# Two transformer layers, delta-rule then softmax attention, over 384 tokens

A Trainium2 kernel in Tile, and a series of changes to it. Each change is traced through the code, then its result is given.

Python coroutines under `Sched` claim an engine with `yield "P"`, `"A"`, `"V"`, `"G"` or `"Q"`, take buffers from `Slots`, and emit instructions in the order of a simulated timeline; the framework derives the waits between engines from the tile accesses. Weights stream through DMA, are split by `t_split` into float32r high and low parts, and each product is three matmuls into a PSUM bank. The eight banks form two groups, three in `self.pj` and five in `self.bk`. `main` runs the delta layer, its feed-forward part, the softmax attention and a second feed-forward part, and `tm` does each output projection. Beside them `t_ada` loads modulation weights and `t_mod` consumes them two buffers at a time.

## The inputs

The reference program's inputs, by name, type and shape:

~~~text
x_prompt: float32 [1, 128, 1024]
x_sample: float32 [1, 256, 1024]
state_delta: float32 [1, 1, 2, 8, 128, 128]
cache_k: float32 [1, 1, 128, 4, 64]
cache_v: float32 [1, 1, 128, 4, 64]
c: float32 [1, 1024]
c_ctx: float32 [1024]
w_ada: float32 [2, 1024, 6144]
b_ada: float32 [2, 6144]
norm_g: float32 [2, 4, 1024]
dn_w_in: float32 [1, 1024, 4128]
dn_conv_w: float32 [1, 3, 3072]
dn_a_log: float32 [1, 2, 8]
dn_dt_bias: float32 [1, 2, 8]
dn_onorm_g: float32 [1, 128]
dn_w_out: float32 [1, 1024, 1024]
at_w_qkv: float32 [1, 1024, 1536]
at_sink: float32 [1, 16]
at_w_o: float32 [1, 1024, 1024]
ffn_w_up: float32 [2, 1024, 5632]
ffn_conv_w: float32 [2, 3, 5632]
ffn_conv_b: float32 [2, 5632]
ffn_w_down: float32 [2, 2816, 1024]
~~~

## The kernel

This version passes the check below. Parts that the changes do not touch are left out, as marked.

~~~python
import math
from collections import deque
from contextlib import ExitStack
import numpy as np
import concourse.bass as bass
import concourse.bacc as bacc
import concourse.tile as tile
from concourse import mybir
from concourse.bass_utils import run_bass_kernel_spmd
F32 = mybir.dt.float32
F32R = mybir.dt.float32r
BF16 = mybir.dt.bfloat16
AF = mybir.ActivationFunctionType
ALU = mybir.AluOpType
D = 1024
KD = 8
NTOK = 384
FF = 2816
KF = 22
H = 8
EPS = 1e-6
NEG = -1.0e30
DKS = 128.0 ** -0.5
STREAMS = ((0, 128), (128, 384))
HALF = (slice(0, 512), slice(512, 1024))
KB = 4
EARLYZ = 4
DN_TILES = ([(h, w) for h in range(KB) for w in range(3)] + [(h, 3) for h in range(EARLYZ)]
            + [(h, w) for h in range(KB, H) for w in range(3)] + [(h, 3) for h in range(EARLYZ, H)])
RB = 3
WB = 4
NB = 3
GOALS = (10, 16, 22)
FILL = ((10, 11, 12), (16, 17, 18), (22, 23))
NVF = 2
TAIL = 3
HOP = 0.07
HOPP = 0.21
MMS = 1
DL1 = 0.25
DL2 = 1.6
DMIN = 0.06
DBW = 360.0
DQ = 0.47
SV = 0.0
ZD = 1
NE = 2
CM = 0
CS = 2
SA = 0.0
SG = 0.08
TABLES = (AF.Silu, AF.Sigmoid, AF.Exp)
GR = 1
GROUPS = ((0, 1), (1, 2), (2, 4), (4, 6), (6, 8))
NP = 5
NFIRST = 6
WINDOW = 4096 / 1200
SAME = dict(P=0.0, A=SA, V=SV, G=SG, Q=0.0)
class Event:
    def __init__(self):
        self.time, self.waiters = None, []
# ... lines 62 to 65 left out
class Task:
    def __init__(self, gen, prio):
        self.gen, self.urgency, self.ready, self.last, self.req = gen, prio, 0.0, None, None
        self.done = Event()
    @property
    def prio(self):
        return self.urgency() if callable(self.urgency) else self.urgency
class Sched:
    def __init__(self):
# ... lines 75 to 77 left out
        self.work = {}
    def spawn(self, gen, prio):
        t = Task(gen, prio)
        self.acts.append(lambda end: self._begin(t, end))
        return t.done
    def set(self, ev):
        self.acts.append(lambda end: self._set(ev, end))
    def put(self, slots, *items):
        for i in items:
            self.acts.append(lambda end, i=i: self._put(slots, i, end))
# ... lines 88 to 95 left out
    def dma(self, nbytes):
        self.use("Q", DQ)
        beg = max(self.start + self.cost + DL1, self.bw)
        self.bw = beg + max(DMIN, nbytes / (DBW * 1e3))
        ev = Event()
        ev.time = self.bw + DL2
        return ev
# ... lines 103 to 111 left out
    def _put(self, slots, item, time):
        slots.items.append((item, time))
        slots.waiters.sort(key=lambda w: w[0].prio)
        while slots.waiters and len(slots.items) >= slots.waiters[0][1]:
            t, n = slots.waiters.pop(0)
            self.runnable.append((t, self._take(t, slots, n)))
# ... lines 118 to 121 left out
    def _advance(self, t, val):
        granted = self.eng is not None
        while True:
# ... lines 125 to 151 left out
            if isinstance(req, Event):
                if req.time is None:
                    req.waiters.append(t)
                    return
                t.ready = max(t.ready, req.time + HOP)
            else:
                slots, n = req
                if len(slots.items) < n or any(w[0].prio <= t.prio for w in slots.waiters):
                    slots.waiters.append((t, n))
                    return
                val = self._take(t, slots, n)
    BIAS = dict(P=0.0, A=0.05, V=0.0, G=0.5, Q=0.0)
# ... lines 164 to 187 left out
    def __init__(self, sched, letter, eng):
        self.sched, self.letter, self.eng, self.table = sched, letter, eng, None
# ... lines 190 to 207 left out
class Net:
    def __init__(self, ctx, tc, ins, outs):
# ... lines 210 to 214 left out
        self.cp = ctx.enter_context(tc.tile_pool(name="const", bufs=1))
        ps = ctx.enter_context(tc.tile_pool(name="ps", bufs=1, space=bass.MemoryType.PSUM))
        self.dp = ctx.enter_context(tc.tile_pool(name="dram", bufs=1, space=bass.MemoryType.DRAM))
        banks = [ps.tile([128, 512], F32, name=f"bank{n}") for n in range(8)]
        self.pj, self.bk = Slots(banks[:3]), Slots(banks[3:])
        self.lent, self.once = [], []
        self.firsts = deque()
        c = self.const
        self.x = c("x", [128, 3, D])
        self.hhi = c("hhi", [128, KD, NTOK], F32R)
        self.hlo = c("hlo", [128, KD, NTOK], F32R)
        self.raws = Slots([c(f"raw{n}", [128, 1024]) for n in range(RB)])
        self.ws = Slots([tuple(c(f"w{p}{n}", [128, 1024], F32R) for p in ("hi", "lo")) for n in range(WB)])
        self.loaded, self.wready = Slots(), Slots()
        self.junk = c("junk", [128, 512], BF16)
        self.stat = [[c(f"stat{b}{q}", [128, 5]) for q in range(2)] for b in range(3)]
    def const(self, name, shape, dtype=F32):
        return self.cp.tile(shape, dtype, name=name)
    def mm(self, out, lhsT, rhs, share=1, **kw):
        self.nc.tensor.matmul(out, lhsT, rhs, **kw)
        n, k, m = math.prod(rhs.shape[1:]), lhsT.shape[0], math.prod(lhsT.shape[1:])
        if rhs.dtype == F32R:
            cost = max(0.114, n / 2400 + 0.0133) if k == 128 else n / 2400 + 0.093
        elif "tile_position" in kw:
            cost = n / 2400
        elif k == 128 and m == 128:
            cost = 2 * max(0.112, 2 * n / 2400 + 0.003)
        else:
            cost = max(0.05, 4 * n / 2400 * (0.5 if k <= 64 or m <= 64 else 1.0))
        self.pe(cost / share, (-(-k // 32), -(-m // 32)))
# ... lines 245 to 252 left out
    def dma(self, out, src):
        ev = self.s.dma(4 * math.prod(out.shape))
        self.nc.sync.dma_start(out=out, in_=src)
        return ev
# ... lines 257 to 270 left out
    def t_split(self):
        for _ in range(self.nw):
# ... lines 273 to 279 left out
            self.s.put(self.wready, w)
    def back(self, slots, item):
        if not any(item is o for o in self.once):
            self.s.put(slots, item)
# ... lines 284 to 288 left out
    def t_tile(self, m, done):
# ... lines 290 to 302 left out
        self.s.set(done)
    def lend(self, *halves):
        self.once += halves
        self.s.put(self.ada, *halves)
    def split(self, src, hi, lo):
        yield "A"
        self.A.activation(hi, src, AF.Copy)
# ... lines 310 to 363 left out
    def t_start(self):
        i, c = self.i, self.const
        yield "V"
        self.V.memset(self.ones, 1.0)
        self.sc = c("sc", [128, KD, 32])
        self.mhalf, self.phalf, self.zero1 = c("mhalf", [128, 4]), c("phalf", [128, 4]), c("zero1", [32, 1])
        for t, v in ((self.sc, 0.0), (self.mhalf, -0.5), (self.phalf, 0.5), (self.zero1, 1.0), (self.zero1[0:16], 0.0)):
            self.V.memset(t, v)
        csil, self.ident = c("csil", [128, 2, KD]), c("ident", [128, 128])
        self.cols, self.sel = c("cols", [128, 3, KD]), c("sel", [128, 2])
        self.cw_dn, self.cw_ff = c("cw_dn", [128, 24, 3]), c("cw_ff", [128, 2, 2 * KF, 4])
        yield "Q"
        ev = self.dma(csil, i["c_both"])
        self.load_x()
        self.s.set(self.loadedx)
        self.dma(self.ident, i["k_ident"])
        for n, tiles in enumerate((2, 0, 2, 0, 2, 0, 0, 0)):
            raw = yield self.slabs, 1
            yield "Q"
            self.s.put(self.adaful, (raw, self.dma(raw, i["w_ada0"][n])))
            if n == 0:
                yield "Q"
                self.dma(self.cols, i["cols0"])
                self.dma(self.sel, i["k_sel"])
                self.s.spawn(self.t_silu(csil, ev), 0)
                self.s.spawn(self.t_split(), self.split_prio)
            yield from self.load_tiles(tiles)
        yield "Q"
        al = c("al", [128, 2, 16])
        ev = self.dma(self.tri, i["k_tri"])
        self.dma(al[:, 0, :], i["dn_a_log"].partition_broadcast(128))
        self.al = al, self.dma(al[:, 1, :], i["dn_dt_bias"].partition_broadcast(128))
        self.dma(self.cw_dn, i["dn_conv_w"])
        self.s.spawn(self.t_load(), 6)
        yield ev
        self.s.set(self.trio)
        yield "Q"
        self.dma(self.cw_ff, i["ffn_conv"])
        self.s.spawn(self.t_ada(), 9)
    def t_silu(self, csil, ev):
        yield ev
        yield "A"
        self.A.activation(self.sc[:, :, 0:2].rearrange("p k s -> p s k"), csil, AF.Silu)
        self.s.set(self.csilu)
    def split_prio(self):
        return 6 if len(self.wready.items) > 1 else 2
    def load_x(self):
        self.dma(self.x[:, 0, :], self.i["x_prompt"])
        self.xev = self.dma(self.x[:, 1:3, :], self.i["x_sample"].rearrange("(b p) d -> p b d", p=128))
    def t_ada(self):
        for l, n, half in self.msrc:
            raw = yield self.ada, 1
            yield "Q"
            self.s.put(self.adaful, (raw, self.dma(raw, self.i["w_ada"][l, n, half])))
    def mod_prio(self):
        return 0 if not self.started else 9 if self.mod_count < self.mod_goal or self.filling else 20
    def t_mod(self):
        self.mdram = [self.dp.tile([4, 2, 6 * D], F32, name=f"mdram{l}") for l in range(2)]
        self.adram = [[self.dp.tile([2, D], F32, name=f"adram{l}{q}") for q in range(2)] for l in range(2)]
        self.gdram = [[self.dp.tile([2, D], F32, name=f"gdram{l}{q}") for q in range(2)] for l in range(2)]
        self.abs = [self.const(f"ab{n}", [32, 128]) for n in range(2)]
        yield self.csilu
        for g in range(len(GROUPS)):
            yield from self.mod_first(g)
        for raw in self.ada0:
            self.s.put(self.ada, raw)
        for l in range(2):
            wrote = []
            for n in range(4 if l == 0 else 0, 12):
                self.mod_count = 12 * l + n
                fill = [f for f in range(3) if self.mod_count in FILL[f]]
                raws = yield self.adaful, 2
                for _, ev in raws:
# ... lines 437 to 560 left out
    def rstd(self, t, evs=(None, None)):
        if evs[0]:
            yield evs[0]
        yield "V"
        self.V.tensor_scalar(t[:, 4:5], t[:, 0:1], 1.0 / D, EPS, op0=ALU.mult, op1=ALU.add)
        if evs[1]:
            yield evs[1]
        yield "V"
        self.V.scalar_tensor_tensor(t[:, 2:3], t[:, 1:2], 1.0 / D, t[:, 4:5], op0=ALU.mult, op1=ALU.add)
        yield "G"
        self.power(t[:, 3:4], t[:, 2:3], self.mhalf)
# ... lines 572 to 576 left out
    def t_acc(self, b, hf, bank, c):
        sq = self.s.spawn(self.t_square(bank, self.stat[b][0][:, hf:hf + 1]), 1 + 0.1 * b)
        self.s.spawn(self.t_gated(b, hf, bank, c, sq), 1 + 0.1 * b)
        c["sq"][b][hf] = sq
# ... lines 581 to 586 left out
        self.s.set(c["y"][b][hf])
        yield sq
        self.s.put(self.bk if hf == 0 else self.pj, bank)
    def t_block(self, b, c):
        t, prio = self.stat[b], 1 + 0.1 * b
        yield from self.rstd(t[0], c["sq"][b])
        yield self.xev
        evs = [self.s.spawn(self.t_half(b, hf, c), prio) for hf in range(2)]
        if c["nxt"] is None:
            for e in evs:
                yield e
            return
        qs = [self.s.spawn(self.t_quarter(b, g, c), prio) for g in range(2)]
        yield from self.rstd(t[1], c["sq2"][b])
        yield "V"
        self.V.tensor_scalar(c["diags"][b], self.ident, t[1][:, 3:4], None, op0=ALU.mult)
        self.s.set(c["diag"][b])
        for e in qs:
            yield e
        self.s.set(c["ready"][b])
# ... lines 607 to 627 left out
    def t_quarter(self, b, g, c):
# ... lines 629 to 644 left out
        tok = slice(b * 128, (b + 1) * 128)
        hi, lo = self.hhi[:, 4 * g:4 * g + 4, tok], self.hlo[:, 4 * g:4 * g + 4, tok]
        yield "A"
        self.A.activation(hi, pv, AF.Copy)
        yield "V"
        self.V.tensor_tensor(lo, pv, hi.bitcast(F32), op=ALU.subtract)
        self.s.put(self.bk, bank)
        self.s.set(c["rg"][b][g])
    def t_first(self, b):
        t = self.stat[b][1]
        yield self.xev
        for hf, e in enumerate("AV"):
            yield e
            if e == "A":
                self.square(self.x[:, b, HALF[hf]], t[:, hf:hf + 1])
            else:
                x = self.x[:, b, HALF[hf]]
# ... lines 662 to 696 left out
    def hslices(self):
        return [(self.hhi[:, k, :], self.hlo[:, k, :]) for k in range(KD)]
    def t_act(self, act, ready, plan, uses, full):
        seen = set()
        for pieces in plan:
            for k, _ in pieces:
# ... lines 703 to 711 left out
                if k in self.spare:
                    self.lend(self.spare.pop(k))
    def tm(self, act, ready, plan, l, w, tail, nxt, hook=None):
        uses = {}
        for pieces in plan:
            for k, _ in pieces:
                uses[k] = uses.get(k, 0) + 1
        full = {k: Event() for k in uses}
        self.s.spawn(self.t_act(act, ready, plan, uses, full), 3)
        left = {hf: sum(h == hf for t in plan for _, h in t) for hf in range(2)}
        grid = lambda n: [[Event() for _ in range(n)] for _ in range(3)]
        ctx = dict(nxt=nxt, rg=grid(2), sq=grid(2), y=grid(2), sq2=grid(2), xa=grid(2), diag=[Event() for _ in range(3)], ready=[Event() for _ in range(3)])
        total = dict(left)
        acc = {}
        def piece(b, k, hf, wt, j, first, last):
            hi, lo = wt
            ah, al = full[k].val
            t, c = slice(b * 128, (b + 1) * 128), HALF[j]
            o = acc[hf][b]
            self.mm(o, ah[:, t], hi[:, c], start=first, stop=False)
            self.mm(o, ah[:, t], lo[:, c], start=False, stop=False)
            self.mm(o, al[:, t], hi[:, c], start=False, stop=last)
        held = []
        for n, pieces in enumerate(plan):
            if n == (len(plan) // 2 if hook else 0):
                pool = hook() if hook else self.pool
                if hook:
                    pool = yield from pool
                ctx["gate"] = pool.tile([128, 2, D], F32, name="gate"), Event()
                self.s.spawn(self.t_rows(self.gates[l, w], self.gdram[l][w], *ctx["gate"]), 3)
                if nxt is not None:
                    ctx["arow"] = pool.tile([128, 2, D], F32, name="arow"), Event()
                    ctx["diags"] = [pool.tile([128, 128], F32, name=f"diag{b}") for b in range(3)]
                    ctx["shift"] = [pool.tile([128, n], F32R, name=f"shift{n}{m}") for m, n in enumerate((128, 128, 16))], Event()
                    self.s.spawn(self.t_shift(self.AB[nxt], *ctx["shift"]), 3)
                    self.s.spawn(self.t_rows(self.AB[nxt], self.adram[nxt[0]][nxt[1]], *ctx["arow"]), 3)
            wt = yield self.wready, 1
            for k, _ in pieces:
                yield full[k]
            if n >= len(plan) - tail:
                held.append((wt, pieces))
                continue
            for j, (k, hf) in enumerate(pieces):
                if hf not in acc:
                    acc[hf] = yield (self.bk if hf == 0 else self.pj), 3
                for b in range(3):
                    yield "P"
                    piece(b, k, hf, wt, j, left[hf] == total[hf], left[hf] == 1)
                left[hf] -= 1
                uses[k] -= 1
                if not uses[k] and k < self.recycle:
                    self.s.put(self.ahs, full[k].val)
            self.s.put(self.ws, wt)
        base = dict(left)
        if nxt is not None:
            self.boundary = Event()
        for hf in range(2):
            if not left[hf]:
# ... lines 770 to 772 left out
        for b in range(3):
            for hf in range(2):
                for wt, pieces in held:
                    for j, (k, h) in enumerate(pieces):
                        if h == hf:
                            yield "P"
                            piece(b, k, hf, wt, j, False, left[hf] == 1)
                            left[hf] -= 1
                    if b == 2 and hf == max(h for _, h in pieces):
                        self.s.put(self.ws, wt)
                if base[hf]:
                    left[hf] = base[hf]
                    self.t_acc(b, hf, acc[hf][b], ctx)
            evs.append(self.s.spawn(self.t_block(b, ctx), 1 + b * 0.1))
        if nxt is not None:
            self.nearly = NE
            self.s.spawn(self.fm_first(NE, [([r[g] for r in ctx["rg"]], range(4 * g, 4 * g + 4), slice(0, NTOK)) for g in range(2)]), 10)
            self.s.set(self.fill[2 * l + w])
            evs.append(self.filled[2 * l + w])
        for e in evs:
            yield e
# ... lines 794 to 796 left out
    def ffn(self, l, nxt):
        tc = self.tc
        with tc.tile_pool(name=f"ffn{l}", bufs=1) as pool:
            self.pool = pool
            g = pool.tile([128, KF, NTOK], F32, name="g")
            u = pool.tile([128, 4, 512], F32, name="u")
            us = [Slots([u[:, 2 * h + n, :NTOK] for n in range(2)]) for h in range(2)]
            self.t512 = Slots([pool.tile([128, 512], F32, name=f"y{n}") for n in range(6)])
            self.ahs = Slots([tuple(pool.tile([128, NTOK], F32R, name=f"a{p}{n}") for p in "hl") for n in range(2)])
            self.recycle = KF - 1
            ready = [[Event()] for _ in range(KF)]
            for t in range(KF):
                if l == 0 and t == 10:
                    self.mod_goal = GOALS[1]
                first = Event()
                for h in range(2):
                    bank = yield from self.fm()
                    self.s.spawn(self.t_up(l, t, h, bank, us, g, first, ready[t][0]), 4)
            self.s.put(self.ahs, *self.hslices())
            if l == 0:
                self.lend(*[pool.tile([128, 4, 512], F32, name=f"adb{n}") for n in range(2)])
                self.s.spawn(self.t_lend([e for r in ready for e in r], u), 20)
                self.spare[5] = g.rearrange("p k t -> p (k t)")[:, :2048].rearrange("p (j c) -> p j c", j=4)
            yield from self.tm(g, ready, [[(k, 0), (k, 1)] for k in range(KF)], l, 1, TAIL, nxt)
# ... lines 821 to 840 left out
    def t_gates(self, bank, pool):
# ... lines 842 to 855 left out
        self.beta = pool.tile([128, 3, 16], F32, name="beta")
        x, y, z, z2, q, g, x0 = (pool.tile([128, 3, 16], F32, name=f"g{n}") for n in range(7))
# ... lines 858 to 888 left out
        self.gd = self.dp.tile([8, 2, NTOK], F32, name="gcdram")
        evs = [self.s.spawn(self.t_grow(gv, grow, d), 1) for d in range(2)]
        self.gc, tot, self.egc, self.negc, self.ekl, self.etot = (
            pool.tile([128, 3, 16], F32, name=f"gc{n}") for n in range(6))
# ... lines 893 to 924 left out
    def workspace(self, n):
        w = self.scratch(1056 * n, 12, 32)
        return dict(w=w, Z=w[:, 0:6], W=w[:, 6:12], V1=self.scratch(1056 * n + 384, 6, 32), V2=self.scratch(1056 * n + 576, 3, 32),
                    T=self.scratch(1056 * n + 672, 3, 64), V3=self.scratch(1056 * n + 864, 3, 64))
    def delta(self, pool, nxt):
        tc, i, s = self.tc, self.i, self.s
        with ExitStack() as late:
            inner = ExitStack()
            hp = inner.enter_context(tc.tile_pool(name="dn2", bufs=1))
            t = lambda n, shape, dt=F32: hp.tile(shape, dt, name=n)
            self.maskt, self.mask16 = t("maskt", [128, 2, 128]), t("mask16", [128, 6, 32])
            self.og = t("og", [128, 1])
            self.vfs = Slots([t(f"vf{n}", [128, NTOK]) for n in range(NVF)])
            self.dms = Slots([t(f"dm{n}", [128, 2, NTOK]) for n in range(2)])
            heads = [dict(S=t(f"S{n}", [128, 2, 2, 128]), kq=t(f"kq{n}", [128, 2, NTOK]), kt=t(f"kt{n}", [128, 3, 128]),
                          vs=t(f"vs{n}", [128, 3, 128]), ss=t(f"ss{n}", [128, 2, 3]), se=t(f"se{n}", [128, 2, 3]),
                          rc=t(f"rc{n}", [128, 2, 3]), sk=t(f"sk{n}", [128, 3]), rq=t(f"rq{n}", [128, 3]),
                          cc=t(f"cc{n}", [128, 3, 2, 3])) for n in range(KB)]
            self.hslots = Slots(heads)
            nqs = [dict(N=t(f"N{n}", [128, 6, 128]), Q=t(f"Q{n}", [128, 6, 128]), Y=t(f"Y{n}", [128, 6, 128]),
                        zeroed=Event(), nd=self.dp.tile([99072], F32, name=f"nd{n}"), zd=self.dp.tile([24576], F32, name=f"zd{n}"))
                   for n in range(NB)]
            self.nqs = Slots(nqs)
            self.sol = Slots([{n: t(n, [48, 16, 16]) for n in ("X", "inv", "tmp")}])
            works = [self.workspace(n) for n in range(2)]
            self.works = Slots(works)
            self.mains = Slots([dict(X=self.scratch(2304, 6, 128).rearrange("p (s d) t -> p s d t", s=3), Xc=t("Xc", [128, 2, 2, 128]),
                                     R=t("R", [128, 2, 128]), sn=t("sn", [128, 2, 128]))])
            self.norms = Slots([dict(osb=t(f"osb{n}", [128, 3, 128]), **{k: t(f"{k}{n}", [128, 3]) for k in ("so", "rt", "rs")})
                                for n in range(2)])
            self.odone = odone = [[Event()] for _ in range(H)]
            self.gateh, self.written = set(), set()
            s.spawn(self.t_zero(nqs, works), 8)
            hs, chains = {}, []
            for h, which in DN_TILES:
                if which == 3 and h >= EARLYZ:
                    self.mod_goal = GOALS[0]
                if which == 0:
                    hs[h] = yield self.hslots, 1
                    hs[h]["ev"] = [Event() for _ in range(3)]
                    s.spawn(self.t_state(h, hs[h]), 5)
                bank = yield from self.fm()
                if which == 3:
                    s.spawn(self.t_z(h, bank, odone[h][0]), 4)
                else:
                    s.spawn(self.t_in(h, which, bank, hs[h]), 4)
                    if which == 2:
                        chains.append(s.spawn(self.t_chain(h, hs[h]), 1 + 0.1 * h))
            def hook():
                for e in chains + [o[0] for o in odone]:
                    yield e
                inner.close()
                pp = late.enter_context(tc.tile_pool(name="dn3", bufs=1))
                self.t512 = Slots([pp.tile([128, 512], F32, name=f"y{n}") for n in range(6)])
                yield "Q"
                self.load_x()
                self.lend(*[pp.tile([128, 4, 512], F32, name=f"adb{n}") for n in range(4)])
                return pp
            self.ahs, self.recycle = Slots(self.hslices()), 0
            plan = [[(2 * j, hf), (2 * j + 1, hf)] for hf in (1, 0) for j in range(4)]
            yield from self.tm(self.oact, odone, plan, 0, 0, min(TAIL, 3), nxt, hook)
    def t_zero(self, nqs, works):
        i = self.i
        yield "Q"
        self.dma(self.og, i["dn_onorm_g"])
        self.dma(self.maskt, i["k_maskt"])
        self.dma(self.mask16, i["k_mask16"])
        for nq in nqs:
            yield "G"
            self.G.memset(nq["Y"], 0.0)
            yield "Q"
            ev = self.dma(nq["zd"].rearrange("(p r) -> p r", p=128), nq["Y"].rearrange("p a b -> p (a b)")[:, :192])
            yield ev
            self.s.set(nq["zeroed"])
        yield "G"
        for w in works:
            self.G.memset(w["T"][0:32, :, 32:64], 0.0)
            self.G.memset(w["T"][96:128, :, 0:32], 0.0)
# ... lines 1003 to 1066 left out
    def t_chain(self, h, t):
# ... lines 1068 to 1093 left out
        N, Q, Y = nq["N"], nq["Q"], nq["Y"]
# ... lines 1095 to 1188 left out
        yield "V"
        V.scalar_tensor_tensor(o["rs"], o["rs"], DKS, t["rq"], op0=ALU.mult, op1=ALU.mult)
        for b in range(3):
            V.tensor_scalar(osb[:, b, :], osb[:, b, :], o["rs"][:, b:b + 1], None, op0=ALU.mult)
# ... lines 1193 to 1205 left out
                A.activation(self.oact[:, h, :], bank[:, :NTOK], AF.Copy, scale=self.og)
            else:
                V.tensor_scalar(self.oact[:, h, :], bank[:, :NTOK], self.og, None, op0=ALU.mult)
        s.put(self.bk, bank)
        s.put(self.norms, o)
        yield xc0
        s.put(self.hslots, t)
    def t_main_back(self, ev, m):
        yield ev
        self.s.put(self.mains, m)
    def t_copy(self, out, src, bank):
        yield "V"
        self.V.tensor_copy(out, src)
    def t_context(self, h, t, Xc, px, sn, held, copied):
        yield "A"
        for d in range(2):
            self.A.activation(Xc[:, 0, d, :], px[:, 0, d, :], AF.Copy, scale=t["cc"][:, 2, d, 0:1])
        yield copied
        self.s.put(self.bk, held)
        bank = yield self.bk, 1
        yield "P"
        for d in range(2):
            self.mm(bank[:, d * 128:(d + 1) * 128], t["kt"][:, 0, :], Xc[:, 0, d, :], start=True, stop=True)
        yield "A"
        self.A.copy(sn, bank[:, :256].rearrange("p (d t) -> p d t", d=2))
# ... lines 1231 to 1234 left out
    def t_inverse(self, h, N, Y, nq):
        s, G, V, A = self.s, self.G, self.V, self.A
        nd, zd = nq["nd"], nq["zd"]
        full = lambda a: a.rearrange("(p r) -> p r", p=6)[:, :16384].rearrange("p (j i) -> j p i", i=128)
        yield from self.load(full(nd), N)
        w = yield self.sol, 1
# ... lines 1241 to 1295 left out
        s.put(self.bk, bank)
        placed = s.spawn(self.t_place(w, Y), prio)
        jobs = ((0, q4[0], q4[1]), (1, q4[3], q4[2]), (0, q4[2], q4[3]), (1, q4[1], q4[0]))
        bank = yield self.bk, 1
        pv = bank[:, :96].rearrange("p (a b) -> p a b", a=3)
        yield "P"
        for p in range(3):
            for d, a, b in jobs:
                self.mm(pv[b, p, :], N[a, 3 * d + p, b], Ts(d, a, p), share=4, start=True, stop=True)
        yield "A"
        A.copy(V2, pv)
        s.put(self.bk, bank)
        banks = yield self.bk, 2
        pt, py = (bank[:, :96].rearrange("p (a b) -> p a b", a=3) for bank in banks)
        yield "P"
        for p in range(3):
            for d, a, b in jobs[:2]:
                self.mm(pt[b, p, :], Ys(d, b, p), V2[b, p, :], share=2, start=True, stop=True)
        for p in range(3):
            for d, a, b in jobs:
                self.mm(py[a, p, :], V2[b, p, :], Ys(d, b, p), share=4, start=True, stop=True)
        yield "V"
        V.tensor_copy(T[q4[1], :, 0:32], pt[q4[1]])
        V.tensor_copy(T[q4[2], :, 32:64], pt[q4[2]])
        s.put(self.bk, banks[0])
        out = s.spawn(self.t_off(jobs, Y, yd, py, banks[1]), prio)
        yield placed
        jobs = tuple((d, slice(64 * d, 64 * d + 64), slice(64 - 64 * d, 128 - 64 * d)) for d in range(2))
        bank = yield self.bk, 1
        pv = bank[:, :192].rearrange("p (a b) -> p a b", a=3)
        yield "P"
        for p in range(3):
            for d, a, b in jobs:
                self.mm(pv[b, p, :], N[a, 3 * d + p, b], T[a, p, :], share=2, start=True, stop=True)
        yield "A"
# ... lines 1331 to 1333 left out
        bank = yield self.bk, 1
        py = bank[:, :192].rearrange("p (a b) -> p a b", a=3)
        yield "P"
        for p in range(3):
            for d, a, b in jobs:
                self.mm(py[a, p, :], V3[b, p, :], Y[b, 3 - 3 * d + p, b], share=2, start=True, stop=True)
        for d, a, b in jobs:
            yield "AV"
            self.copy(Y[a, yd(d), b], py[a])
        s.put(self.bk, bank)
        s.put(self.works, w)
    def t_place(self, w, Y):
# ... lines 1346 to 1349 left out
        for m in range(4):
            r = slice(32 * m, 32 * m + 32)
            yield "AG"
            self.copy(Y[r, :, r], w["w"][r, 3:9])
    def t_off(self, jobs, Y, yd, py, bank):
        for d, a, b in jobs:
            yield "AV"
            self.copy(Y[a, yd(d), b], py[a])
        self.s.put(self.bk, bank)
    def attention(self, nxt):
        tc, i, s = self.tc, self.i, self.s
        with tc.tile_pool(name="at", bufs=1) as pool:
            self.pool = pool
            t = lambda n, shape, dt=F32: pool.tile(shape, dt, name=n)
            self.oact = t("o", [128, KD, NTOK])
            self.amask, self.rope = t("amask", [128, 2, 384]), t("rope", [128, 2, 256])
            self.kT, self.kcT, self.kn = t("kT", [128, 2, NTOK]), t("kcT", [128, 2, 128]), t("kn", [128, 256])
            self.vt = t("vt", [128, 4, 256])
            kc, self.sink = t("kc", [128, 256]), t("sink", [128, 8, 2])
            self.xss = Slots([t(f"xs{n}", [128, NTOK]) for n in range(2)])
            self.sws = Slots([(t(f"sw{n}", [128, 256]), t(f"rc{n}", [128, 256])) for n in range(2)])
            qs = t("q", [128, 4, 512])
            self.qs = Slots([qs[:, n, :NTOK] for n in range(4)])
            ps = t("P", [128, NP * 768])
            self.Ps = Slots([dict(P=ps[:, 768 * n:768 * (n + 1)].rearrange("p (h k) -> p h k", h=2),
                                  **{k: t(f"{k}{n}", [128, 2]) for k in ("m2", "nm", "l2", "es")}) for n in range(NP)])
            self.PTs = Slots([t(f"PT{n}", [128, 384]) for n in range(4)])
            self.t512 = Slots([t(f"y{n}", [128, 512]) for n in range(6)])
            yield "Q"
            e1 = self.dma(kc, i["cache_k"])
            self.dma(self.rope, i["k_rope"])
            self.dma(self.amask, i["k_amask"])
            self.dma(self.vt[:, 3, :], i["cache_v"])
            self.inev = self.dma(self.sink, i["at_sink"].partition_broadcast(128))
            kev, done = [Event() for _ in range(3)] + [self.inev], []
            for u in range(2):
                bank = yield from self.fm()
                kev.append(s.spawn(self.t_key(u, bank), 2))
            kev.append(s.spawn(self.t_cache(kc, e1), 3))
            yield from self.query(0, kev, done)
            ws = []
            for _ in range(2):
                w = yield self.wready, 1
                ws.append(w)
            for b in range(3):
                bank = yield self.bk, 1
                tok = slice(b * 128, (b + 1) * 128)
                for k in range(KD):
                    hi, lo = ws[k // 4]
                    wh, wl = hi[:, (k % 4) * 256:(k % 4 + 1) * 256], lo[:, (k % 4) * 256:(k % 4 + 1) * 256]
                    if k % 2 == 0:
                        yield "P"
                    self.mm(bank[:, :256], self.hhi[:, k, tok], wh, start=(k == 0), stop=False)
                    self.mm(bank[:, :256], self.hhi[:, k, tok], wl, start=False, stop=False)
                    self.mm(bank[:, :256], self.hlo[:, k, tok], wh, start=False, stop=(k == KD - 1))
                if b == 2:
                    for w in ws:
                        self.s.put(self.ws, w)
                s.spawn(self.t_value(b, bank, kev[b]), 3)
            for ti in range(1, 8):
                if ti == 3:
                    self.mod_goal = GOALS[2]
                yield from self.query(ti, kev, done)
            self.ahs, self.recycle = Slots(self.hslices()), 0
            self.s.spawn(self.t_lend([e for d in done for e in d], qs, ps[:, :2048].rearrange("p (j c) -> p j c", j=4)), 20)
            yield from self.tm(self.oact, done, [[(k, 0), (k, 1)] for k in range(KD)], 1, 0, TAIL, nxt)
# ... lines 1416 to 1479 left out
    def t_unit(self, ti, b, q, done):
# ... lines 1481 to 1512 left out
        PT = []
# ... lines 1514 to 1540 left out
    def copy(self, out, src):
        if self.s.eng == "A":
            self.A.copy(out, src)
        else:
            {"V": self.V, "G": self.G}[self.s.eng].tensor_copy(out, src)
    def run(self):
        i = self.i
        pair = lambda a: [a[:, :1024], a[:, 1024:]]
        two = lambda a: [t for c in range(a.shape[0]) for t in pair(a[c])]
        q = two(i["at_w_q"])
        self.wsrc = [i["dn_w_ab"]] + two(i["dn_w_in"]) + two(i["dn_w_out"]) + two(i["ffn_w_up"][0]) + two(i["ffn_w_down"][0])
        self.wsrc += pair(i["at_w_k"]) + q[:1] + pair(i["at_w_v"]) + q[1:] + two(i["at_w_o"])
        self.wsrc += two(i["ffn_w_up"][1]) + two(i["ffn_w_down"][1])
        self.nw = len(self.wsrc)
        self.msrc = [(l, n, half) for l in range(2) for n in range(12) for half in range(2) if l or n > 3]
        self.s.spawn(self.main(), 10)
        with self.tc.manual_schedule():
            self.s.run()
        assert self.finished
    def main(self):
        c = self.const
        self.AB = {(l, w): Event() for l in range(2) for w in range(2) if l or w}
        self.gates = {(l, w): Event() for l in range(2) for w in range(2)}
        self.csilu, self.loadedx, self.early = Event(), Event(), Slots()
        self.abk, self.hk = [Event() for _ in range(KD)], [Event() for _ in range(KD)]
        self.adaful = Slots()
        self.started = self.finished = False
# ... lines 1568 to 1570 left out
        self.filling = False
        self.fill, self.filled = [Event() for _ in FILL], [Event() for _ in FILL]
        self.ab0 = c("ab00", [128, 2, 2, 8])
        self.ada0 = [c(f"ada{n}", [128, 4, 512]) for n in range(2)]
        self.ada = Slots()
        self.modev = Slots([c(f"modev{n}", [128, 512]) for n in range(2)])
        self.mrows = Slots([dict(m=c("mrow", [32, 4, 128]), b=c("brow", [32, 128]), g=c("grow", [32, 128]), r=c("mrow2", [32, 128]))])
        with self.tc.tile_pool(name="dn1", bufs=1) as dn1:
            yield from self.begin(dn1)
            yield from self.delta(dn1, (0, 1))
        yield from self.ffn(0, (1, 0))
        yield from self.attention((1, 1))
        yield from self.ffn(1, None)
        self.finished = True
    def begin(self, dn1):
        self.oact = dn1.tile([128, KD, NTOK], F32, name="o")
        self.tri, self.ones = dn1.tile([128, 2, 128], F32, name="tri"), dn1.tile([128, 128], F32, name="ones")
        self.decays, self.gated, self.trio, self.abread = (Event() for _ in range(4))
        with self.tc.tile_pool(name="start", bufs=1) as pool:
            t = lambda n, shape, dt=F32: pool.tile(shape, dt, name=n)
            self.slabs = Slots([t(f"first{n}", [128, 4, 512]) for n in range(3)] + self.ada0)
            self.t512 = Slots([t(f"y{n}", [128, 512]) for n in range(6)])
            self.xT, self.junk2 = t("xT", [128, KD, NTOK]), t("junk2", [128, 512])
            once = [t(f"rawf{n}", [128, 1024]) for n in range(3)], [tuple(t(f"wf{p}{n}", [128, 1024], F32R) for p in "hl") for n in range(2)]
            self.once = once[0] + once[1]
            self.raws.items.extend((o, 0.0) for o in once[0])
            self.ws.items.extend((o, 0.0) for o in once[1])
            self.xev = Event()
            self.s.spawn(self.t_start(), 0)
            self.s.spawn(self.t_mod(), self.mod_prio)
            yield self.loadedx
            done = [self.s.spawn(self.t_first(b), 1) for b in range(3)]
            for k in range(KD):
                self.s.spawn(self.t_hk(k, done), 1 + 0.1 * k)
            for m in range(NFIRST):
                self.firsts.append(Event())
                self.s.spawn(self.t_tile(m, self.firsts[m]), 10 + 0.1 * m)
            ends = list(self.firsts)
            for e in self.hk:
                yield e
            self.started = True
            bank = yield from self.fm()
            self.s.spawn(self.t_gates(bank, dn1), 1)
            for e in ends + [self.abread]:
                yield e
def _constants():
# ... lines 1617 to 1620 left out
    bwd = p[:, None] >= p[None, :]
    k["k_tri"] = np.stack([fwd, bwd], 1).astype(np.float32)
    k["k_maskt"] = np.where(np.stack([fwd, bwd], 1), np.float32(0), np.float32(NEG)).astype(np.float32)
    half = (p // 16) % 2
    same = (p[:, None] // 32) == (p[None, :] // 32)
# ... lines 1626 to 1648 left out
def _tm(w):
    return w.reshape(-1, 2, 128, 1024).transpose(0, 2, 1, 3).reshape(-1, 128, 2048)
def layouts(a):
    i = {}
    i["x_prompt"] = a["x_prompt"][0]
    i["x_sample"] = a["x_sample"][0]
    i["state_delta"] = a["state_delta"][0, 0]
    i["cache_k"] = a["cache_k"][0, 0].reshape(128, 256)
    i["cache_v"] = a["cache_v"][0, 0].reshape(128, 256)
    i["c_both"] = np.stack([a["c_ctx"].reshape(8, 128).T, a["c"][0].reshape(8, 128).T], 1)
    i["cols0"] = np.stack([v.reshape(8, 128).T for v in (a["b_ada"][0, :1024], a["b_ada"][0, 1024:2048], a["norm_g"][0, 0])], 1)
    i["w_ada"] = a["w_ada"].reshape(2, 2, 4, 128, 12, 512).transpose(0, 4, 1, 3, 2, 5)
    w = a["w_ada"][0][:, :2048].reshape(8, 128, 2, 8, 128)
    slabs = []
    for g0, g1 in GROUPS:
        t = w[:, :, :, g0:g1].reshape(8, 128, 256 * (g1 - g0)).transpose(1, 0, 2)
        slabs += np.split(t, g1 - g0, axis=1)
    i["w_ada0"] = np.stack([t.reshape(128, 4, 512) for t in slabs])
    i["b_ada"] = a["b_ada"]
    i["norm_g"] = a["norm_g"]
    w = a["dn_w_in"][0]
    t = _fm(w[:, :4096])
    i["dn_w_in"] = _pair(np.stack([t[8 * (1, 0, 2, 3)[w_] + h] for h, w_ in DN_TILES]))
    ab = np.zeros((1024, 128), w.dtype)
    ab[:, :32] = w[:, 4096:]
    i["dn_w_ab"] = _fm(ab)[0].reshape(128, 1024)
    cw = a["dn_conv_w"][0].reshape(3, 3, 8, 128)
    i["dn_conv_w"] = cw[:, [1, 0, 2]].transpose(3, 2, 1, 0).reshape(128, 24, 3)
    i["dn_a_log"] = a["dn_a_log"][0].reshape(-1)
    i["dn_dt_bias"] = a["dn_dt_bias"][0].reshape(-1)
    i["dn_onorm_g"] = a["dn_onorm_g"][0].reshape(128, 1)
    wo = a["dn_w_out"][0].reshape(4, 2, 128, 2, 512).transpose(3, 0, 2, 1, 4)[::-1]
    i["dn_w_out"] = wo.reshape(4, 2, 128, 1024).transpose(0, 2, 1, 3).reshape(4, 128, 2048)
    w = a["at_w_qkv"][0]
    perm = [4 * (2 * u + hh) + r for u in range(2) for r in range(4) for hh in range(2)]
    q = w[:, :1024].reshape(1024, 16, 64)[:, perm].reshape(1024, 1024)
    i["at_w_q"] = _pair(_fm(q))
    i["at_w_k"] = _pair(_fm(w[:, 1024:1280]))[0]
    i["at_w_v"] = w[:, 1280:].reshape(8, 128, 256).transpose(1, 0, 2).reshape(128, 2048)
    i["at_sink"] = a["at_sink"][0][perm]
    i["at_w_o"] = _tm(a["at_w_o"][0].reshape(16, 64, 1024)[perm].reshape(1024, 1024))
    up = []
    for l in range(2):
        t = _fm(a["ffn_w_up"][l])
        up.append(_pair(np.stack([t[KF * h + j] for j in range(KF) for h in range(2)])))
    i["ffn_w_up"] = np.stack(up)
    cw = a["ffn_conv_w"].reshape(2, 3, 44, 128).transpose(3, 0, 2, 1)
    cb = a["ffn_conv_b"].reshape(2, 44, 128, 1).transpose(2, 0, 1, 3)
    i["ffn_conv"] = np.concatenate([cw, cb], 3)
    i["ffn_w_down"] = np.stack([_tm(a["ffn_w_down"][l]) for l in range(2)])
    i.update(_constants())
    return {n: np.ascontiguousarray(v) for n, v in i.items()}
OUTS = {"y_prompt": (128, 1024), "y_sample": (256, 1024), "state_delta_new": (2, 8, 128, 128),
        "cache_k_new": (128, 256), "cache_v_new": (128, 256)}
SHAPES = {"y_prompt": (1, 128, 1024), "y_sample": (1, 256, 1024), "state_delta_new": (1, 1, 2, 8, 128, 128),
          "cache_k_new": (1, 1, 128, 4, 64), "cache_v_new": (1, 1, 128, 4, 64)}
def kernel(**inputs):
    arrays = layouts({n: np.asarray(v) for n, v in inputs.items()})
    nc = bacc.Bacc("TRN2", target_bir_lowering=False, num_devices=1)
    ins = {n: nc.dram_tensor("in_" + n, list(v.shape), F32, kind="ExternalInput").ap() for n, v in arrays.items()}
    outs = {n: nc.dram_tensor("out_" + n, list(s), F32, kind="ExternalOutput").ap() for n, s in OUTS.items()}
# ... lines 1710 to 1714 left out
~~~

## The check

Each version is built for the chip and then run in the instruction-level simulator with its race detector on. The run must end, and the outputs must be finite and agree with the reference within bounds. A version can fail by a data race (a PSUM bank conflict among them), a semaphore race, a deadlock, NaN or inf, wrong values, a read of memory that it has not written, or a refusal by the build. The simulator fills memory that was never written with NaN and refuses most reads of bytes that still belong to an earlier tile. Tile gives a tile its slot at its first write; tiles of one tag take their slots in the order in which the code first writes them, while other ready work may be reordered; a deadlock over slots is found when the kernel is built.

## Change 1, to the kernel above

~~~diff
--- before.py
+++ after.py
@@ -1305,8 +1305,8 @@
         yield "A"
         A.copy(V2, pv)
         s.put(self.bk, bank)
-        banks = yield self.bk, 2
-        pt, py = (bank[:, :96].rearrange("p (a b) -> p a b", a=3) for bank in banks)
+        bank = yield self.bk, 1
+        pt, py = (bank[:, 96 * n:96 * n + 96].rearrange("p (a b) -> p a b", a=3) for n in range(2))
         yield "P"
         for p in range(3):
             for d, a, b in jobs[:2]:
@@ -1317,8 +1317,7 @@
         yield "V"
         V.tensor_copy(T[q4[1], :, 0:32], pt[q4[1]])
         V.tensor_copy(T[q4[2], :, 32:64], pt[q4[2]])
-        s.put(self.bk, banks[0])
-        out = s.spawn(self.t_off(jobs, Y, yd, py, banks[1]), prio)
+        out = s.spawn(self.t_off(jobs, Y, yd, py, bank), prio)
         yield placed
         jobs = tuple((d, slice(64 * d, 64 * d + 64), slice(64 - 64 * d, 128 - 64 * d)) for d in range(2))
         bank = yield self.bk, 1
~~~

In `t_inverse`, `pt` and `py` become two 96-column ranges of one PSUM bank instead of two banks, and `t_off` returns that bank. Two things are to be checked: whether the matmuls into `pt` and `py` leave each other's results intact when they write the same partitions of one bank, and whether `bank` returns to `self.bk` only after every copy out of both ranges is issued.

The `pt` loop covers `jobs[:2]`. For job `(1, q4[3], q4[2])` it writes `pt[b, p, :]` in quarter `q4[2]`, and its stationary operand `Ys(d, b, p)` also lies in `q4[2]`. The `py` loop writes `py[a, p, :]` with `V2[b, p, :]` stationary; for job `(0, q4[2], q4[3])` it writes `q4[2]` from rows in `q4[3]`. Both loops follow one `yield "P"` with no wait between them.

Columns 0–95 and 96–191 are disjoint, and `start=True` clears bits, not data. The row tiles differ, however: `q4[2]` for that `pt` product, `q4[3]` for that `py` product. The Trainium skill's PSUM page says writes from different row tiles into one bank and quadrant collide unless software orders them. The first two `py` jobs write `q4[0]` and `q4[3]`, which `pt` never touches; the third meets `q4[2]`.

Both `V.tensor_copy` calls on `pt` precede the spawn of `t_off`, which puts `bank` back after its four copies. The return holds; the unordered matmul writes race.

Verdict: it fails with a data race.

Result: the version failed with a data race.

~~~text
PsumBankConflict: PSUM bank conflict (core 0): PE WRITE(bank5_68) and the earlier PE WRITE(bank5_68) both use PSUM bank 5, partitions 64-95, and nothing orders them: the earlier instruction is PE instruction #573 and engine PE is only synchronized with PE instructions through #565. PSUM collision: two Tensor Engine matmuls from different row tiles (stationary operands at SBUF partitions 64 and 96, tiling mode 32x32) write the same PSUM bank quadrant (partitions 64-95 and 64-95) without ordering. The PE array runs different row tiles of one tiling mode concurrently; on trn2 this is NRT error 1004 (PSUM_COLLISION) at 4 or more fp32 columns per matmul and silently wrong sums at 1-2 columns. Order the two with a semaphore wait, or put them on different banks. (neuron-cc's scheduler fences such pairs, in a pass concourse does not run; Tile serializes the accesses to each PSUM bank.)
[cut]
~~~

## Change 2, to the kernel above

This one passes the check and is taken as given; later changes start from it.

~~~diff
--- before.py
+++ after.py
@@ -45,6 +45,7 @@
 SV = 0.0
 ZD = 1
 NE = 2
+DN_OUT = ((1, 0), (1, 1), (1, 2), (0, 0), (0, 1), (0, 2), (1, 3), (0, 3))
 CM = 0
 CS = 2
 SA = 0.0
@@ -408,8 +409,8 @@
     def split_prio(self):
         return 6 if len(self.wready.items) > 1 else 2
     def load_x(self):
-        self.dma(self.x[:, 0, :], self.i["x_prompt"])
-        self.xev = self.dma(self.x[:, 1:3, :], self.i["x_sample"].rearrange("(b p) d -> p b d", p=128))
+        self.xev = [self.dma(self.x[:, 0, :], self.i["x_prompt"])]
+        self.xev += 2 * [self.dma(self.x[:, 1:3, :], self.i["x_sample"].rearrange("(b p) d -> p b d", p=128))]
     def t_ada(self):
         for l, n, half in self.msrc:
             raw = yield self.ada, 1
@@ -590,7 +591,7 @@
     def t_block(self, b, c):
         t, prio = self.stat[b], 1 + 0.1 * b
         yield from self.rstd(t[0], c["sq"][b])
-        yield self.xev
+        yield self.xev[b]
         evs = [self.s.spawn(self.t_half(b, hf, c), prio) for hf in range(2)]
         if c["nxt"] is None:
             for e in evs:
@@ -652,7 +653,7 @@
         self.s.set(c["rg"][b][g])
     def t_first(self, b):
         t = self.stat[b][1]
-        yield self.xev
+        yield self.xev[b]
         for hf, e in enumerate("AV"):
             yield e
             if e == "A":
@@ -733,7 +734,7 @@
             self.mm(o, al[:, t], hi[:, c], start=False, stop=last)
         held = []
         for n, pieces in enumerate(plan):
-            if n == (len(plan) // 2 if hook else 0):
+            if n == (len(plan) - tail if hook else 0):
                 pool = hook() if hook else self.pool
                 if hook:
                     pool = yield from pool
@@ -929,6 +930,8 @@
     def delta(self, pool, nxt):
         tc, i, s = self.tc, self.i, self.s
         with ExitStack() as late:
+            mp = late.enter_context(tc.tile_pool(name="dnh", bufs=1))
+            mems = [mp.tile([128, 2048], F32, name=f"head{n}") for n in range(KB)]
             inner = ExitStack()
             hp = inner.enter_context(tc.tile_pool(name="dn2", bufs=1))
             t = lambda n, shape, dt=F32: hp.tile(shape, dt, name=n)
@@ -936,10 +939,11 @@
             self.og = t("og", [128, 1])
             self.vfs = Slots([t(f"vf{n}", [128, NTOK]) for n in range(NVF)])
             self.dms = Slots([t(f"dm{n}", [128, 2, NTOK]) for n in range(2)])
-            heads = [dict(S=t(f"S{n}", [128, 2, 2, 128]), kq=t(f"kq{n}", [128, 2, NTOK]), kt=t(f"kt{n}", [128, 3, 128]),
-                          vs=t(f"vs{n}", [128, 3, 128]), ss=t(f"ss{n}", [128, 2, 3]), se=t(f"se{n}", [128, 2, 3]),
+            heads = [dict(mem=m, S=m[:, :512].rearrange("p (d e t) -> p d e t", d=2, e=2), kq=m[:, 512:1280].rearrange("p (w t) -> p w t", w=2),
+                          kt=m[:, 1280:1664].rearrange("p (b t) -> p b t", b=3), vs=m[:, 1664:].rearrange("p (b t) -> p b t", b=3),
+                          ss=t(f"ss{n}", [128, 2, 3]), se=t(f"se{n}", [128, 2, 3]),
                           rc=t(f"rc{n}", [128, 2, 3]), sk=t(f"sk{n}", [128, 3]), rq=t(f"rq{n}", [128, 3]),
-                          cc=t(f"cc{n}", [128, 3, 2, 3])) for n in range(KB)]
+                          cc=t(f"cc{n}", [128, 3, 2, 3])) for n, m in enumerate(mems)]
             self.hslots = Slots(heads)
             nqs = [dict(N=t(f"N{n}", [128, 6, 128]), Q=t(f"Q{n}", [128, 6, 128]), Y=t(f"Y{n}", [128, 6, 128]),
                         zeroed=Event(), nd=self.dp.tile([99072], F32, name=f"nd{n}"), zd=self.dp.tile([24576], F32, name=f"zd{n}"))
@@ -978,10 +982,9 @@
                 self.t512 = Slots([pp.tile([128, 512], F32, name=f"y{n}") for n in range(6)])
                 yield "Q"
                 self.load_x()
-                self.lend(*[pp.tile([128, 4, 512], F32, name=f"adb{n}") for n in range(4)])
                 return pp
             self.ahs, self.recycle = Slots(self.hslices()), 0
-            plan = [[(2 * j, hf), (2 * j + 1, hf)] for hf in (1, 0) for j in range(4)]
+            plan = [[(2 * j, hf), (2 * j + 1, hf)] for hf, j in DN_OUT]
             yield from self.tm(self.oact, odone, plan, 0, 0, min(TAIL, 3), nxt, hook)
     def t_zero(self, nqs, works):
         i = self.i
@@ -1209,7 +1212,10 @@
         s.put(self.bk, bank)
         s.put(self.norms, o)
         yield xc0
-        s.put(self.hslots, t)
+        if h < H - 4:
+            s.put(self.hslots, t)
+        else:
+            self.lend(t["mem"].rearrange("p (j c) -> p j c", j=4))
     def t_main_back(self, ev, m):
         yield ev
         self.s.put(self.mains, m)
@@ -1595,7 +1601,6 @@
             self.once = once[0] + once[1]
             self.raws.items.extend((o, 0.0) for o in once[0])
             self.ws.items.extend((o, 0.0) for o in once[1])
-            self.xev = Event()
             self.s.spawn(self.t_start(), 0)
             self.s.spawn(self.t_mod(), self.mod_prio)
             yield self.loadedx
@@ -1677,7 +1682,8 @@
     i["dn_a_log"] = a["dn_a_log"][0].reshape(-1)
     i["dn_dt_bias"] = a["dn_dt_bias"][0].reshape(-1)
     i["dn_onorm_g"] = a["dn_onorm_g"][0].reshape(128, 1)
-    wo = a["dn_w_out"][0].reshape(4, 2, 128, 2, 512).transpose(3, 0, 2, 1, 4)[::-1]
+    wo = a["dn_w_out"][0].reshape(4, 2, 128, 2, 512).transpose(3, 0, 2, 1, 4)
+    wo = np.stack([wo[n] for n in DN_OUT])
     i["dn_w_out"] = wo.reshape(4, 2, 128, 1024).transpose(0, 2, 1, 3).reshape(4, 128, 2048)
     w = a["at_w_qkv"][0]
     perm = [4 * (2 * u + hh) + r for u in range(2) for r in range(4) for hh in range(2)]
~~~

## Change 3, on top of change 2

~~~diff
--- before.py
+++ after.py
@@ -31,7 +31,7 @@
 WB = 4
 NB = 3
 GOALS = (10, 16, 22)
-FILL = ((10, 11, 12), (16, 17, 18), (22, 23))
+FILL = ((11, 12), (16, 17, 18), (22, 23))
 NVF = 2
 TAIL = 3
 HOP = 0.07
@@ -410,7 +410,7 @@
         return 6 if len(self.wready.items) > 1 else 2
     def load_x(self):
         self.xev = [self.dma(self.x[:, 0, :], self.i["x_prompt"])]
-        self.xev += 2 * [self.dma(self.x[:, 1:3, :], self.i["x_sample"].rearrange("(b p) d -> p b d", p=128))]
+        self.xev += [self.dma(self.x[:, b, :], self.i["x_sample"][128 * (b - 1):128 * b]) for b in (1, 2)]
     def t_ada(self):
         for l, n, half in self.msrc:
             raw = yield self.ada, 1
@@ -1212,10 +1212,7 @@
         s.put(self.bk, bank)
         s.put(self.norms, o)
         yield xc0
-        if h < H - 4:
-            s.put(self.hslots, t)
-        else:
-            self.lend(t["mem"].rearrange("p (j c) -> p j c", j=4))
+        s.put(self.hslots, t)
     def t_main_back(self, ev, m):
         yield ev
         self.s.put(self.mains, m)
~~~

The last four heads return to `hslots` instead of lending `mem`, `FILL[0]` starts at 11, and `load_x` loads each sample block by its own DMA. Two things are to be checked: whether `t_mod` gets through count 10 and sets `filled[0]` with only the buffers still reaching `self.ada`, and whether each `xev[b]` stands for the rows of `x` that block `b` reads.

`t_mod` puts the two `ada0` tiles into `self.ada`, and the heads now add none. One count takes `raws = yield self.adaful, 2`, exactly that pair. `back` withholds only tiles listed in `self.once`, and neither `ada0` tile is there, so `t_ada` can load the next two halves into the same pair. Count 10 lies outside `(11, 12)` and belongs to no fill; `mod_prio` ranks it 20 once the goal is 10, which lowers its rank but adds no event to wait for. `tm` sets `fill[0]` before it awaits `filled[0]`, so counts 11 and 12 also pass through the pair.

The former rearrange `"(b p) d -> p b d"` puts rows 0–127 of `x_sample` in `x[:, 1, :]` and rows 128–255 in `x[:, 2, :]`. The slices `128 * (b - 1):128 * b` for `b in (1, 2)` give the same rows. `xev` has three events in block order. `t_first` awaits `xev[b]` and reads `self.x[:, b, HALF[hf]]`; `t_block` awaits the same index before `t_half`. Each event covers its own block.

Verdict: it passes the check.

Result: the version passed the check.

## Change 4, on top of change 2

~~~diff
--- before.py
+++ after.py
@@ -31,7 +31,7 @@
 WB = 4
 NB = 3
 GOALS = (10, 16, 22)
-FILL = ((10, 11, 12), (16, 17, 18), (22, 23))
+FILL = ((11, 12), (16, 17, 18), (22, 23))
 NVF = 2
 TAIL = 3
 HOP = 0.07
@@ -1601,6 +1601,7 @@
             self.once = once[0] + once[1]
             self.raws.items.extend((o, 0.0) for o in once[0])
             self.ws.items.extend((o, 0.0) for o in once[1])
+            self.xev = Event()
             self.s.spawn(self.t_start(), 0)
             self.s.spawn(self.t_mod(), self.mod_prio)
             yield self.loadedx
@@ -1682,8 +1683,7 @@
     i["dn_a_log"] = a["dn_a_log"][0].reshape(-1)
     i["dn_dt_bias"] = a["dn_dt_bias"][0].reshape(-1)
     i["dn_onorm_g"] = a["dn_onorm_g"][0].reshape(128, 1)
-    wo = a["dn_w_out"][0].reshape(4, 2, 128, 2, 512).transpose(3, 0, 2, 1, 4)
-    wo = np.stack([wo[n] for n in DN_OUT])
+    wo = a["dn_w_out"][0].reshape(4, 2, 128, 2, 512).transpose(3, 0, 2, 1, 4)[::-1]
     i["dn_w_out"] = wo.reshape(4, 2, 128, 1024).transpose(0, 2, 1, 3).reshape(4, 128, 2048)
     w = a["at_w_qkv"][0]
     perm = [4 * (2 * u + hh) + r for u in range(2) for r in range(4) for hh in range(2)]
~~~

`FILL[0]` now starts at 11, `begin` sets `self.xev` to an `Event` before `t_start`, and `layouts` orders `dn_w_out` by a reversal of halves instead of by `DN_OUT`. Two things are to be checked: whether `self.xev` is the list from `load_x` whenever `t_first` or `t_block` indexes it, and whether the tile order in `dn_w_out` matches the `plan` that `delta` passes to `tm`.

`t_start` calls `self.load_x()`, which rebinds `self.xev` to a three-entry list, and only then `self.s.set(self.loadedx)`. `begin` reaches `yield self.loadedx` before it spawns `t_first`, and `hook` calls `load_x` again before `tm` spawns `t_block`. The `Event` is therefore replaced before any printed indexing.

After `transpose(3, 0, 2, 1, 4)` the first two axes of `wo` are half and head pair. `[::-1]` reverses the halves, so the tiles come as (1,0), (1,1), (1,2), (1,3), (0,0), (0,1), (0,2), (0,3). `plan` follows `DN_OUT`: (1,0), (1,1), (1,2), (0,0), (0,1), (0,2), (1,3), (0,3). `tm` pairs each `pieces` with the next tile from `self.wready`.

At entry 3, heads 0 and 1 meet the half-1 weights of heads 6 and 7 and add into `acc[0]`. Entries 4, 5 and 6 receive (0,0), (0,1) and (0,2) where (0,1), (0,2) and (1,3) are meant. Every shape agrees, so nothing stops the run. Both halves of the projection are wrong, and so is everything after it; the delta state does not pass through it.

Verdict: it gives wrong values.

Result: the version gave wrong values.

~~~text
output 0 (1, 128, 1024): relative error 3.015e-01 (under 2e-2 is asked for); farthest at (0, 123, 79): 0.4063090682029724 for -3.187124252319336
output 1 (1, 256, 1024): relative error 3.171e-01 (under 2e-2 is asked for); farthest at (0, 49, 99): -3.138169527053833 for 1.1888344287872314
output 2 (1, 1, 2, 8, 128, 128): relative error 2.917e-06 (under 2e-2 is asked for); farthest at (0, 0, 1, 1, 104, 9): 0.6558691263198853 for 0.6558759808540344
output 3 (1, 1, 128, 4, 64): relative error 2.865e-01 (under 2e-2 is asked for); farthest at (0, 0, 55, 1, 34): 1.6604890823364258 for 0.3553711771965027
output 4 (1, 1, 128, 4, 64): relative error 2.855e-01 (under 2e-2 is asked for); farthest at (0, 0, 55, 2, 10): 2.2093851566314697 for 3.4998960494995117
~~~
